# A change to a kernel

A Trainium2 kernel in raw Bass. Each change is traced through the code before it is run; then its result is given, and at the end why.

## The inputs

From the reference program:

~~~python
D_MODEL = 1024
BATCH = 1
SEQ = 1024
DEPTH = 2
RG_WIDTH = D_MODEL // 2
RG_BLOCKS = 8
RG_BLOCK = RG_WIDTH // RG_BLOCKS
CONV_WIDTH = 4
RG_C = 8.0
GLA_HEADS = 4
GLA_VDIM = D_MODEL // 2
GLA_KDIM = GLA_VDIM // 2
GLA_HK = GLA_KDIM // GLA_HEADS
GLA_HV = GLA_VDIM // GLA_HEADS
GLA_LOWRANK = 16
GLA_GATE_TAU = 16.0
GLA_CHUNK = 64
EVEN_IN = 2 * RG_WIDTH + 2 * GLA_KDIM + 2 * GLA_VDIM + GLA_LOWRANK
MIX_WIDTH = RG_WIDTH + GLA_VDIM
FOX_HEADS = 16
FOX_HD = D_MODEL // FOX_HEADS
FOX_BLOCK = 128
ODD_IN = 4 * D_MODEL + FOX_HEADS
D_FF = 4 * D_MODEL
N_EVEN = (DEPTH + 1) // 2
N_ODD = DEPTH // 2
ALPHA = (2 * DEPTH) ** 0.25
BETA = (8 * DEPTH) ** -0.25
LN_EPS = 1e-5
RMS_EPS = 1e-6
DEPTH_2 = 1
D_MIX = D_MODEL
D_A = D_MIX // 2
D_B = D_MIX - D_A
HEADS_A = 4
HEAD_DIM_A = D_A // HEADS_A
HEADS_B = 8
CHUNK = 128
CONV_B_WIDTH = 31
D_FF_2 = 2816
CONV_F_WIDTH = 3
D_IN = 2 * D_A + 2 * D_B
DEEPNORM_ALPHA = (2.0 * DEPTH_2) ** 0.25
_first_inputs = second_inputs
def setup_inputs(seed=0):
    out = dict(first_inputs(seed))
    for name, value in second_inputs(seed + 1).items():
        if name != "x":
            out[name + "_2"] = value
    return out
def setup_inputs(seed=0):
    import zlib
    import numpy as np
    out = dict(_drawn_inputs(seed))
    spreads = {}
    factors = {'ev_conv_b': 2.803,
     'ev_rg_ba': 44.453,
     'ev_rg_bx': 31.743,
     'ev_gla_w_up': 2.748,
     'ev_gla_b_up': 8.0,
     'ev_gla_norm_g': 6.141,
     'od_b_f': 32.28,
     'od_q_norm_g': 8.0,
     'od_k_norm_g': 8.0,
     'mlp_b1': 3.722,
     'mlp_b2': 2.675,
     'ln1_g_2': 2.69}
    for name, (base, spread) in spreads.items():
        noise = np.random.default_rng([zlib.crc32(name.encode()), seed]).standard_normal(out[name].shape)
        drawn = base * np.exp(spread * noise) if base else spread * noise
        out[name] = __import__('jax').numpy.asarray(drawn.astype(out[name].dtype))
    for name, factor in factors.items():
        out[name] = (out[name] * factor).astype(out[name].dtype)
    return out
~~~

## The kernel

This version passes the check below. Parts that the changes do not touch are left out, as marked.

~~~python
from contextlib import ExitStack, contextmanager
import numpy as np
import concourse.bass as bass
from concourse import mybir
F32 = mybir.dt.float32
F32R = mybir.dt.float32r
ALU = mybir.AluOpType
ACT = mybir.ActivationFunctionType
P = 128
D = 1024
SEQ = 1024
HALF = 512
NK = D // P
# ... lines 14 to 57 left out
    def done(self, ins):
        ins.then_inc(self.t.sem, 1)
        self.t.take()
# ... lines 61 to 68 left out
def param_rows(A):
# ... lines 70 to 72 left out
    out["ada_b"] = r(A["ada_b"].rearrange("l j n -> (l j n)"))
# ... lines 74 to 89 left out
        self.after = {}
# ... lines 91 to 206 left out
def build(nc, A, out):
    ctx = ExitStack()
    with ctx:
        base = 16512
        end = nc.sbuf_usable_end
        def at(name, shape, offset, dt=F32):
            size = int(np.prod(shape[1:])) * 4
            assert offset + size <= end, (name, offset + size, end)
            return nc.alloc_sbuf_tensor_at(name, shape, dt, offset=offset)
        KB = 1024
# ... lines 217 to 220 left out
        PV_W = 768
        names = {}
        def small(name, shape, dt=F32):
            nonlocal o
            t = at(name, shape, o, dt)
            names[name] = o
            o += (int(np.prod(shape[1:])) * 4 + 31) // 32 * 32
            return t
        PV = small("PV", [P, PV_W])
        VEC = small("VEC", [P, 29 * NK])
        MOD = small("MOD", [P, 4, 24])
        IDENT = small("IDENT", [P, P])
        ONES = small("ONES", [P, P])
        BLK = small("BLK", [P, P])
        MASKC = small("MASKC", [P, P])
        CS = small("CS", [P, NK])
        EPSL = small("EPSL", [P, 1])
        EPSR = small("EPSR", [P, 1])
        QKG = small("QKG", [P, 2])
        MASKA = small("MASKA", [P, P], F32R)
        MXT, NMX, RSUM, RINV = (small(n, [P, 16]) for n in ("MXT", "NMX", "RSUM", "RINV"))
        BF = small("BF", [16, 1])
        IDENTR = small("IDENTR", [P, P], F32R)
        RS = small("RS", [P, NT])
        BST8 = at("BST8", [P, NT, 12], base + 96 * KB + 4 * 656)
        MV8 = at("MV8", [P, NT, 2], base + 96 * KB + 4 * 752)
        WH = [at(f"WH{i}", [P, 1024], o + 8 * KB * i, F32R) for i in range(NSLOT)]
        WL = [at(f"WL{i}", [P, 1024], o + 8 * KB * i + 4 * KB, F32R) for i in range(NSLOT)]
        WR = [at(f"WR{i}", [P, 1024], o + 8 * KB * i + 4 * KB) for i in range(NSLOT)]
        RAW = [at(f"RAW{i}", [P, 1024], o + 4 * KB * i) for i in range(NRAW)]
        scr = {n: o + 8 * KB * (n + 1) for n in range(9)}
        WH.append(at("WHF", [P, P], scr[3] + 64 * KB, F32R))
        WL.append(at("WLF", [P, P], scr[3] + 64 * KB + 512, F32R))
        WR.append(at("WRF", [P, P], scr[3] + 64 * KB + 512))
        PS = nc.alloc_psum_tensor("PS", [P, 8 * HALF], F32)
        bank = lambda i, w=HALF: PS[:, i * HALF:i * HALF + w]
        sems = {}
        def S(name):
            if name not in sems:
                sems[name] = ctx.enter_context(nc.semaphore(name))
            return sems[name]
        prow = param_rows(A)
        pcol, r = {}, 0
        for n, ap in prow.items():
            pcol[n] = r
# ... lines 266 to 271 stand in the diff
        vcol = {}
        def vec(name, w=NK):
            if name not in vcol:
                vcol[name] = (sum(x for _, x in vcol.values()), w)
                assert vcol[name][0] + w <= 29 * NK
            a, w = vcol[name]
            return VEC[:, a:a + w]
        plan = Plan()
        view3 = lambda t, k: t[:, :].rearrange("p (k m) -> p k m", k=k)
        def cols(w, m0, width=P):
            return w.rearrange("(k p) m -> p k m", p=P)[:, :, bass.ds(m0, width)]
        def rows2(w, k0, n, m0, width):
            return w.rearrange("(k p) m -> p k m", p=P)[:, bass.ds(k0, n), m0:m0 + width]
        def tile_m(w, m0_of, width=P):
            if width == P:
                return lambda it, r: [(view3(r, NK), cols(w, m0_of(it)))]
            return lambda it, r: [(r[:, 0:NK * width].rearrange("p (k m) -> p k m", k=NK), cols(w, m0_of(it), width))]
        def tile_row(w, k_of):
            return lambda it, r: [(view3(r, 1), rows2(w, k_of(it), 1, 0, D))]
        def tile_t(w, k0, starts):
            w_ = 256 // len(starts)
            return lambda it, r: [(view3(r, 4)[:, :, i * w_:(i + 1) * w_],
                                   w.rearrange("(k p) m -> p k m", p=P)[:, k0:k0 + 4, bass.ds(s(it), w_)])
                                  for i, s in enumerate(starts)]
        ev_in, ev_out = A["ev_w_in"][0], A["ev_w_out"][0]
        od_in, od_out = A["od_w_in"][0], A["od_w_out"][0]
        def plan_even():
            tiles = []
            row = lambda r: (r[:, :], GROW[:, :])
            def tile(src, last, gate=None):
                tiles.append((src, EV_AT[last], len(tiles) % 3, gate))
            def column(m0, last):
                tile(tile_m(ev_in, lambda it: m0), last)
            def row_tile(k, last):
                tile(tile_row(ev_out, lambda it: k), last, row)
            for c in range(4):
                column(c * P, ("x", c, 1))
                column(c * P + RG, ("y", c, 1))
                if c:
                    row_tile(c - 1, ("r", c - 1, 15))
            q0, k0, v0, g0, z0 = 2 * RG, 2 * RG + 256, 2 * RG + 512, 2 * RG + 1024, 2 * RG + 1536
# ... lines 313 to 336 left out
        def plan_odd():
            vg = lambda p: [lambda it, p=p: p * P + 2 * D, lambda it, p=p: p * P + 3 * D]
            def tile(name, p, src, last, gate=None):
                odd_at[name, p] = len(odd_tiles)
                slot = FL_SLOT if name == "fl" else (len(odd_tiles) + 1) % 4
                odd_tiles.append((src, last, slot, gate))
# ... lines 343 to 363 left out
        def plan_spatial():
            w_in, w_out = A["w_in_2"], A["w_out_2"]
            tiles = []
            def tile(src, last):
                tiles.append((src, SP_AT[last], len(tiles) % 4))
# ... lines 369 to 392 left out
            tiles += [(lambda it, r, t=t: [(view3(r, 2), rows2(A["w_down_2"], it * 2, 2, t * 512, 512))],
                       28 + 4 * t + 3, 4 + t) for t in range(2)]
            plan.add("ffn", D_FF2 // 256, tiles, 24, lead=8)
        top = scr[8] + 20 * KB
        GROW = at("GROW", [P, D], top + 8 * KB)
        plan_even()
        plan.claim(range(3, 8))
        plan_mlp(0)
        plan_odd()
        plan_mlp(1)
        plan_spatial()
        plan.claim(range(4, 8))
        plan_ffn()
        PH = plan.phases
        SQ = [at(f"SQ{i}", [P, HALF], top + 2 * KB * i) for i in range(2)]
        rows_at = {1: (scr[8] + 16 * KB, top + 4 * KB), 2: (scr[8] - 4 * KB, scr[8]),
                   4: (scr[4] + 25088, scr[4] + 25088 + 4 * KB), 5: (top + 4 * KB, top + 8 * KB)}
        rows_at[3], rows_at[6] = rows_at[1], rows_at[5]
        XG = {n: at(f"XG{n}", [P, D], a) for n, (a, _) in rows_at.items()}
        XB = {n: at(f"XB{n}", [P, D], b) for n, (_, b) in rows_at.items()}
        PROW = at("PROW", [P, n_ptile, P], scr[3])
        ADM = [at(f"ADM{i}", [P, HALF], scr[8] + (16 + 2 * i) * KB) for i in range(2)]
        ADMS = at("ADMS", [P, 2, HALF], top + 4 * KB)
        HH = at("HH", [P, 4, HALF], scr[8], F32R)
        HL = at("HL", [P, 4, HALF], scr[8] + 8 * KB, F32R)
        FZ = at("FZ", [P, 4, 2 + HALF + 6], scr[6])
        FY = at("FY", [P, 4, HALF], scr[6] + 9 * KB)
        FH = at("FH", [P, 2, SEQ], scr[6] + 17 * KB, F32R)
        FL = at("FL", [P, 2, SEQ], scr[6] + 25 * KB, F32R)
        e0 = scr[3]
        XC = at("XC", [P, SEQ], e0)
        YG = [at(f"YG{i}", [P, SEQ], e0 + (8, 4)[i] * KB) for i in range(2)]
        GR = at("GR", [P, SEQ], e0 + 12 * KB)
        HS = at("HS", [P, SEQ], e0 + 12 * KB)
        GI = at("GI", [P, SEQ], e0 + 16 * KB)
        TH = at("TH", [P, SEQ], e0 + 20 * KB)
        AA = at("AA", [P, SEQ], e0 + 24 * KB)
        XR = at("XR", [P, 3 + SEQ], e0 + 28 * KB)
        MH = at("MH", [P, SEQ], e0 + 37 * KB, F32R)
        ML = at("ML", [P, SEQ], e0 + 41 * KB, F32R)
        ADR = [at(f"ADR{i}", [P, D], e0 + (33, 45, 49)[i] * KB) for i in range(3)]
# ... lines 434 to 440 stand in the diff
        ATT = at("ATT", [P, 2, NT, P], e0)
        ZL = at("ZL", [16, SEQ], e0 + 28 * KB)
        CHM = at("CHM", [P, HALF], e0 + 32 * KB)
        VT = at("VT", [P, NT, 256], e0 + 34 * KB)
        STT_ = at("STT", [P, 16, P], e0 + 42 * KB)
        GMH = [at(f"GMH{i}", [P, SEQ], e0 + (16, 20)[i] * KB, F32R) for i in range(2)]
        GML = [at(f"GML{i}", [P, SEQ], e0 + (24, 54)[i] * KB, F32R) for i in range(2)]
        OO = [at(f"OO{i}", [P, HALF], e0 + 50 * KB + 2 * KB * i) for i in range(2)]
        GSQ = [at(f"GSQ{i}", [P, HALF], (top, e0 + 58 * KB)[i]) for i in range(2)]
        GRS = at("GRS", [P, HALF], top + 2 * KB)
        MASKG = at("MASKG", [P, P], top + 4 * KB)
        WUP = at("WUP", [16, 256], top + 5 * KB)
        DEC = at("DEC", [P, 16], top + 6 * KB)
        d0 = scr[3]
        QH = at("QH", [P, SEQ], d0, F32R)
        QL = at("QL", [P, SEQ], d0 + 4 * KB, F32R)
        KH = at("KH", [P, SEQ], d0 + 8 * KB, F32R)
        KL = at("KL", [P, SEQ], d0 + 12 * KB, F32R)
        QT = at("QT", [P, SEQ], d0 + 16 * KB)
        KT = at("KT", [P, SEQ], d0 + 20 * KB)
        QSQ = [at(f"QSQ{i}", [P, HALF], d0 + 24 * KB + 2 * KB * i) for i in range(2)]
        VG = [at(f"VG{i}", [P, NT, 256], d0 + 28 * KB + 8 * KB * i) for i in range(2)]
        NF = [at(f"NF{i}", [P, SEQ], d0 + 44 * KB + 4 * KB * i) for i in range(2)]
        PR = [at(f"PR{i}", [P, SEQ], d0 + 52 * KB + 4 * KB * i) for i in range(2)]
        FE = at("FE", [16, SEQ], d0 + 52 * KB)
        FC = at("FC", [16, SEQ], d0 + 56 * KB)
        PT = at("PT", [P, SEQ], d0 + 60 * KB)
        MOH = at("MOH", [P, HALF], d0 + 64 * KB, F32R)
        MOL = at("MOL", [P, HALF], d0 + 66 * KB, F32R)
        s0 = scr[4]
        YB = [at(f"YB{i}", [P, CONV_PAD + SEQ], s0 + 4224 * i) for i in range(4)]
        CX = at("CX", [P, 4, HALF], s0 + 16896)
        VS = at("VS", [P, NT, 512], s0 + 25088)
        UU = at("UU", [P, 4, HALF], s0 + 41472)
        YT = at("YT", [P, 4, HALF], s0 + 49664)
        WST = at("WST", [P, 4, P], s0 + 57856)
        TY = at("TY", [P, 4, P], s0 + 59904)
        WSR = at("WSR", [P, 4, P], s0 + 59904)
        BROW = at("BROW", [1, 512], s0 + 61952)
        BST = at("BST", [P, 16, 6], s0 + 64000)
# ... lines 481 to 492 left out
        n_prow_dma = sum((pcol[n] + ap.shape[0] - 1) // P - pcol[n] // P + 1 for n, ap in prow.items())
        block = ctx.enter_context(nc.Block())
        @block.tensor
        def _(pe):
# ... lines 497 to 552 left out
            def out_item(b, tb, mh, parts, signal=None):
                o = PS[:, b * HALF:(b + 1) * HALF]
# ... lines 555 to 561 left out
                for h in halves:
                    for tb, mh in BY_BLOCK[h]:
                        c = slice(mh * HALF, (mh + 1) * HALF)
                        out_item(d_bank(), tb, mh, [(t[0][:, c], t[1][:, c], xh[:, half(h)], xl[:, half(h)])
                                                    for t, xh, xl in rows])
            def t_bank(key):
                i = T_AT[key]
                before = T_BEFORE[i]
                if before is not None and before[0] == "u":
                    pe.wait_ge(S(f"u_ready{before[2]}"), NK * before[1] + before[3] + 1)
                elif before is not None:
                    pe.wait_ge(S("t_free"), T_AT[before] + 1)
                return bank(T_BANK[i])
            def t_u(n, h, *ks):
                for k in ks:
                    if n:
                        pe.wait_ge(S("xh"), 8 * (n - 1) + 4 * h + 4)
                    b = t_bank(("u", n, h, k))
                    for t in range(4):
                        mm = pe.transpose(b[:, t * P:(t + 1) * P], X[:, 4 * h + t, k * P:(k + 1) * P], IDENT[:, :])
                    mm.then_inc(S("t_done"), 1)
            def t_vector(key, v):
                b = t_bank(key)
                k0 = key[2] % 2 * 4
                for k in range(4):
                    mm = pe.matmul(b[:, k * P:(k + 1) * P], v[:, k0 + k:k0 + k + 1].broadcast_to([P, P]), IDENT[:, :],
                                   start=True, stop=True, skip_group_check=True)
                mm.then_inc(S("t_done"), 1)
            def t_rows(n, *js):
                for j in js:
                    v = (pv("ln2_g_2", 0, NK), pv("ln2_b_2", 0, NK)) if n == 6 else (vec(f"xg{n}"), vec(f"xb{n}"))
                    t_vector(("x", n, j), v[j // 2])
            def t_gate(g):
                for j in range(2):
                    t_vector(("g", g, j), MOD[:, g, 16:24])
            def ada_columns(sums, col, b=7):
                ada_sum.take()
                for i, s in enumerate(sums):
                    mm = pe.matmul(bank(b)[:, col(i)], s, ONES[:, 0:1], start=True, stop=True,
                                   skip_group_check=True)
                mm.then_inc(S("ada_done"), 1)
# ... lines 603 to 618 stand in the diff
                tiles = [(WH[t[2]], WL[t[2]]) for t in ph["tiles"]]
                def up(i, h, fresh=None):
                    if h == 0:
                        w_ready.take()
                    u_item(tiles[i], h, fresh=fresh)
                def down(quad, h, first, take=0):
                    banks = [d_bank() for _ in quad]
                    for q in range(2):
                        if first:
                            h_ready.take(2)
                        if take:
                            w_ready.take(take)
                        for b, (tb, mh) in zip(banks, quad):
                            x = slice((tb % 4) * P, (tb % 4 + 1) * P)
                            t = tiles[4 + 2 * mh + q]
                            for k in range(2):
                                c = slice(k * HALF, (k + 1) * HALF)
                                i = 2 * q + k
                                last = i == 3
                                pe.matmul(bank(b), HH[:, i, x], t[0][:, c], start=(i == 0), stop=False)
                                pe.matmul(bank(b), HL[:, i, x], t[0][:, c], start=False, stop=False)
                                mm = pe.matmul(bank(b), HH[:, i, x], t[1][:, c], start=False, stop=last)
                            if last:
                                mm.then_inc(done, 1)
                def columns(it, j):
                    ada_columns([ADMS[:, j, i * P:(i + 1) * P] for i in range(4)],
                                lambda i: bass.ds(it * 4 + (24 * j + i), 1))
                q0, q1 = BY_COLUMN[0][0:4], BY_COLUMN[0][4:8]
                up(0, 0, fresh=n)
                t_rows(n, 0, 1)
                up(1, 0)
                t_rows(n, 2, 3)
                up(2, 0)
                t_u(n, 1, 0, 1)
                up(3, 0)
                t_u(n, 1, 2, 3)
                down(q0, 0, True, 1)
                t_u(n, 1, 4, 5)
                down(q1, 0, False, 1)
                t_u(n, 1, 6, 7)
                up(0, 1, fresh=n)
                for i in range(1, 4):
                    up(i, 1)
                down(BY_COLUMN[1][0:4], 1, True)
                down(BY_COLUMN[1][4:8], 1, False)
                if l == 0:
                    pe.wait_ge(S("t_free"), T_AT["u", 1, 1, 7] + 1)
                pairs = [(w_ready, 8), (a_free, 8), (d_free, 16), (h_ready, 8)] + ([(ada_sum, 2)] if l == 0 else [])
                with rounds(pe, 6, *pairs) as it:
                    for h in range(2):
                        for i in range(4):
                            up(i, h)
                        for g in range(2):
                            down(BY_COLUMN[h][4 * g:4 * g + 4], h, g == 0, 1 - h)
                            if g == 0 and l == 0:
                                columns(it, h)
                for i in range(4):
                    up(i, 0)
                w_ready.take(4)
                down(BY_BLOCK[0][0:4], 0, True)
                down(BY_BLOCK[0][4:8], 0, False)
                if l == 0:
                    pe.wait_ge(S("mod_ready"), 5)
                up(0, 1)
                up(1, 1)
                t_u(n + 1, 0, 0, 1)
                up(2, 1)
                t_u(n + 1, 0, 2, 3)
                up(3, 1)
                t_u(n + 1, 0, 4, 5)
                down(BY_BLOCK[1][0:4], 1, True)
                t_u(n + 1, 0, 6, 7)
                down(BY_BLOCK[1][4:8], 1, False)
            h_ready = Tally(pe, S("h_ready"), 2)
            def even():
                ph, turn_w = PH["even"], [0]
                def tile():
                    turn_w[0] += 1
                    return w_tile(ph, turn_w[0] - 1)
                def first_x(k):
# ... lines 699 to 704 stand in the diff
                            pe.wait_ge(S("x_in1"), 16)
                        t_u(0, 1, k - 4)
                def first_y(k):
                    if k >= 4:
                        t_u(0, 1, k)
                def gate_row(k):
                    if k == 3:
                        pe.wait_ge(S("mod_ready"), 3)
                        t_gate(0)
                def gates(c):
                    for h in range(2):
                        pe.wait_ge(S("xc_ready"), 2 * c + h + 1)
                        pe.wait_ge(S("wg_in"), 64 * (c + 1))
                        for w in (WGA, WGX):
                            b = a_bank()
                            pe.matmul(bank(b), w[:, :], XC[:, half(h)], start=True, stop=True).then_inc(done, 1)
                def rows(c):
                    t = tile()
                    pe.wait_ge(S("m_ready"), c + 1)
                    out_rows([(t, MH, ML)])
                def mod_columns(r):
                    pe.wait_ge(S("t_free"), T_AT["g", 0, 1] + 1)
                    ada_columns(blocks(ADRS[r % 2]), lambda i: slice(8 * r - 8 + i, 8 * r - 7 + i))
                for c in range(4):
                    x, y = tile(), tile() if c else None
                    if c == 0:
                        u_item(x, 0, fresh=0, between=first_x)
                        y = tile()
                        u_item(y, 0, between=first_y)
                        u_item(x, 1, fresh=0)
                        u_item(y, 1)
                    else:
                        u_item(x, 0)
                        u_item(y, 0)
                        if c == 1:
                            ada_columns(blocks(ADRS[0]), lambda i: slice(16 + i, 17 + i), 5)
                        u_item(x, 1, between=gate_row if c == 1 else None)
                        u_item(y, 1)
                    gates(c)
                    if c:
# ... lines 745 to 751 left out
                for p in range(2):
# ... lines 753 to 769 left out
                    for g in range(2):
                        b = d_bank()
                        for t in range(4):
                            mm = pe.transpose(PS[:, b * HALF + t * P:b * HALF + (t + 1) * P],
                                              B[4][:, (4 * g + t) * P:(4 * g + t + 1) * P], IDENT[:, :])
                        mm.then_inc(done, 1)
                    for hh in range(2):
                        r = slice(64 * hh, 64 * hh + 64)
                        for g in range(2):
                            b = d_bank()
                            for t in range(4):
                                c = slice((4 * g + t) * P, (4 * g + t + 1) * P)
                                mm = pe.matmul(PS[:, b * HALF + t * P:b * HALF + (t + 1) * P],
# ... lines 783 to 785 left out
                    def states(t):
                        for e in range(2):
                            b = d_bank()
                            r = slice(64 * e, 64 * e + 64)
                            for i in range(2):
                                mm = pe.matmul(PS[:, b * HALF + i * 256:b * HALF + (i + 1) * 256],
# ... lines 792 to 794 left out
                    def mixed(u):
# ... lines 796 to 798 left out
                        for t in range(4 * h, 4 * h + 4):
                            o = PS[:, b * HALF + (t % 4) * P:b * HALF + (t % 4 + 1) * P]
                            pe.matmul(o, VT[:, t, hh * P:(hh + 1) * P], ATT[:, hh, t, :],
                                      start=(t % 4 == 0), stop=False, skip_group_check=True)
                        for n in range(8 * h, 8 * h + 8):
                            o = PS[:, b * HALF + (n % 8) * 64:b * HALF + (n % 8 + 1) * 64]
# ... lines 805 to 825 left out
                    pe.wait_ge(S("mod_ready"), 4)
# ... lines 827 to 846 left out
            def odd(fresh):
# ... lines 848 to 919 left out
                def scores(n):
# ... lines 921 to 928 left out
                    for c in range(0, w, HALF):
                        e = min(c + HALF, w)
                        o = PS[:, c:e]
# ... lines 932 to 934 left out
                    pe.matmul(PS[:, q], IDENTR[:, :], MASKA[:, :],
                              start=False, stop=True, skip_group_check=True).then_inc(S("od_s"), 1)
                def turn_probs(n):
# ... lines 938 to 941 left out
                    for s in range(tb + 1):
                        if s == 4 and WIDE[n]:
                            pe.wait_ge(S("od_ptd"), WIDE[n])
                        mm = pe.transpose(PS[:, 2 * HALF + s * P:2 * HALF + (s + 1) * P],
                                          PR[n % 2][:, s * P:(s + 1) * P], IDENT[:, :])
# ... lines 947 to 961 left out
                def turn_out(p, g):
# ... lines 963 to 965 left out
                    for t in range(4):
                        mm = pe.transpose(PS[:, 7 * HALF + t * P:7 * HALF + (t + 1) * P],
                                          VG[p % 2][:, 4 * g + t, P:2 * P], IDENT[:, :])
# ... lines 969 to 1036 left out
            def spatial(fresh):
# ... lines 1038 to 1046 left out
                def t_conv(h, *ts):
# ... lines 1048 to 1050 left out
                    for t in ts:
                        b = t_bank(("c", h, t))
                        for c in range(4):
                            mm = pe.transpose(b[:, c * P:(c + 1) * P], CX[:, c, t * P:(t + 1) * P], IDENT[:, :])
                        mm.then_inc(S("t_done"), 1)
                def t_back(h, *cs):
                    pe.wait_ge(S("lb_n"), h + 1)
                    pe.wait_ge(S("sp_cx"), 6 + 2 * h)
                    for c in cs:
                        b = t_bank(("d", h, c))
                        for t in range(4):
                            mm = pe.transpose(b[:, t * P:(t + 1) * P], YT[:, t, c * P:(c + 1) * P], IDENT[:, :])
                        mm.then_inc(S("t_done"), 1)
                def mix(h):
                    pe.wait_ge(S("va_n"), h + 1)
                    for c in range(4):
                        b = sp_d_bank()
                        for t in range(4):
                            mm = pe.matmul(PS[:, b * HALF + t * P:b * HALF + (t + 1) * P],
# ... lines 1070 to 1081 left out
                def t_mix():
                    pe.wait_ge(S("sp_in"), 16)
                    b = t_bank(("w", 0))
                    for hh in range(4):
                        mm = pe.transpose(b[:, hh * P:(hh + 1) * P], WSR[:, hh, :], IDENT[:, :])
# ... lines 1087 to 1206 left out
        def _(act):
# ... lines 1208 to 1213 left out
            col = lambda t, j: t[:, j:j + 1]
            def a_bank():
                gd.take()
                turn[0] += 1
                return bank((turn[0] - 1) % NA)
            def settle():
                act.sem_inc(S("act_turn"), 1)
            def free(ins):
                ins.then_inc(S("a_free"), 1)
                mine.skip()
            ada_step = Tally(act, S("ada_step"), 6 * NK)
            ada_row = lambda l, j, k, n: A["ada_w"][l, j].rearrange("(k p) m -> p k m", p=P)[:, k:k + n, :]
            def block_stds(h):
                act.wait_ge(S("nv"), nv_done[0] + 1)
                nv_done[0] += 1
                act.activation(RS[:, 4 * h:4 * h + 4], MV8[:, 4 * h:4 * h + 4, 1], ACT.Sqrt, bias=EPSL[:, :])\
                    .then_inc(S("ns"), 1)
            nv_done = [0]
            def t_take(key):
                act.wait_ge(S("t_done"), T_AT[key] + 1)
                return bank(T_BANK[T_AT[key]])
            def t_u(n, h, *ks):
                ug, ub = (MOD[:, 0, 8:16], MOD[:, 0, 0:8]) if n == 0 else norm_vec(n)
                for k in ks:
                    b = t_take(("u", n, h, k))
                    act.activation(UH[:, k, half(h)], b, ACT.Identity, bias=col(ub, k), scale=col(ug, k))
                    act.activation(b, b, ACT.Identity, bias=col(ub, k), scale=col(ug, k)).then_inc(S("t_free"), 1)
            def t_rows(n, *js):
                for j in js:
                    b = t_take(("x", n, j))
                    act.activation((XG, XB)[j // 2][n][:, half(j % 2)], b, ACT.Copy).then_inc(S("t_free"), 1)
            def t_gate(g):
                for j in range(2):
                    b = t_take(("g", g, j))
                    act.activation(GROW[:, half(j)], b, ACT.Copy).then_inc(S("t_free"), 1)
            act.sem_inc(S("a_free"), NA)
            ev_wa, ev_wx = A["ev_rg_wa"][0], A["ev_rg_wx"][0]
            def gate_blocks(c):
                for w, t in ((ev_wa, WGA), (ev_wx, WGX)):
                    for i in range(2):
# ... lines 1254 to 1260 stand in the diff
                at_row = 0
                while at_row < ap.shape[0]:
                    r = pcol[n] + at_row
# ... lines 1264 to 1279 stand in the diff
            chain.done(act.activation(le, le, ACT.Exp, scale=-1.0))
            act.activation(ll, le, ACT.Ln, bias=1.0).then_inc(S("lam_e"), 1)
            def even():
                go = Tally(act, S("gla_o"))
                def ev_bank(key):
                    gd.wait_at(EV_AT[key] + 1)
                    turn[0] += 1
                    return bank((turn[0] - 1) % NA)
                def issue(*js):
                    for j in js:
                        if j >= 3:
                            act.wait_ge(S("ada_step"), 2 * NK + j - 2)
                        r, k = j // NK, j % NK
                        src = A["ada_w"][0, 0 if r == 0 else 1].rearrange("(k p) m -> p k m", p=P)
                        m = 2 * D if r == 0 else (r - 1) * D
                        act.dma_start(ADR[j % 3][:, :], src[:, k, m:m + D]).then_inc(S(f"ada_in{j % 3}"), 16)
                def xr(c, h):
                    b = ev_bank(("x", c, h))
                    if c and h == 0:
                        act.wait_ge(S("xc_ready"), 2 * c)
                        act.wait_ge(S("rg_gx"), c)
                    act.activation(XR[:, 3 + h * HALF:3 + (h + 1) * HALF], b, ACT.Copy)
                    free(act.activation(XC[:, half(h)], b, ACT.Identity, bias=pv("ev_conv_b", c),
                                        scale=pv("ev_conv_w", 12 + c)))
                def yr(c, h):
                    b = ev_bank(("y", c, h))
                    free(act.activation(YG[c % 2][:, half(h)], b, ACT.Gelu_apprx_tanh))
                def gates(c):
                    if c == 0:
                        act.wait_ge(S("lam_ready"), 1)
                    else:
                        act.wait_ge(S("m_ready"), c)
                    for h in range(2):
                        free(act.activation(GR[:, half(h)], ev_bank(("ga", c, h)), ACT.Sigmoid, bias=pv("ev_rg_ba", c)))
                        free(act.activation(GI[:, half(h)], ev_bank(("gx", c, h)), ACT.Sigmoid, bias=pv("ev_rg_bx", c)))
                    mine.wait_at(0)
                    act.activation(AA[:, :], GR[:, :], ACT.Exp, scale=vec("lam8", 4)[:, c:c + 1])
                    chain.done(act.activation(TH[:, :], GR[:, :], ACT.Tanh, scale=vec("lam8n", 4)[:, c:c + 1]))
                    act.activation(HS[:, :], AA[:, :], ACT.Square).then_inc(S("rg_a"), 1)
                def root(c):
                    act.wait_ge(S("rg_th"), c + 1)
                    act.activation(TH[:, :], TH[:, :], ACT.Sqrt).then_inc(S("rg_a"), 1)
                def high(c):
                    if c:
                        gd.wait_at(EV_AT["r", c - 1, 15] + 1)
                    act.wait_ge(S("rg_hs"), c + 1)
                    act.activation(MH[:, :], HS[:, :], ACT.Copy).then_inc(S("rg_a"), 1)
# ... lines 1327 to 1334 stand in the diff
                issue(0, 1, 2)
                t_u(0, 1, 0, 1, 2, 3)
                xr(0, 0)
                t_u(0, 1, 4, 5, 6, 7)
                yr(0, 0)
                issue(3)
                xr(0, 1)
                issue(4)
                yr(0, 1)
                issue(5)
                gates(0)
                issue(6, 7)
                scale_x(0, 1, 2, 3)
                root(0)
                issue(8)
                scale_x(4, 5, 6, 7)
                issue(9, 10)
                for c, late, wide, end in ((1, (11, 12), (13, 14, 15, 16), (17,)), (2, (18, 19), (20, 21, 22, 23), (24,)),
                                           (3, (25, 26), (27, 28, 29), (30,))):
                    gate_blocks(c)
                    xr(c, 0)
                    yr(c, 0)
                    high(c - 1)
                    xr(c, 1)
                    if c == 1:
                        t_gate(0)
                    yr(c, 1)
                    issue(*late)
                    gates(c)
                    issue(*wide)
                    root(c)
                    issue(*end)
                act.wait_ge(S("xc_ready"), 8)
                for h in range(2):
                    free(act.activation(ZL[:, half(h)], ev_bank(("z", h))[0:16], ACT.Copy))
                high(3)
                act.wait_ge(S("rg_gx"), 4)
                act.wait_ge(S("m_ready"), 4)
                issue(31)
                for p in range(2):
                    for h in range(2):
# ... lines 1376 to 1382 left out
                    for m, t, s in (("q", B[5], 0.125), ("k", B[6], 1.0)):
                        for h in range(2):
                            free(act.activation(t[:, half(h)], ev_bank((m, p, h)), ACT.Copy, scale=s))
# ... lines 1386 to 1390 left out
                    for t in range(NT):
                        free(act.activation(VT[:, t, :], ev_bank(("v", p, t))[:, 0:256], ACT.Copy))
# ... lines 1393 to 1396 left out
                    def square(u):
# ... lines 1398 to 1400 left out
                        act.activation(OO[u % 2][:, :], b, ACT.Copy)
# ... lines 1402 to 1409 left out
                    def high_o(u):
                        go.take()
                        act.activation(GMH[u % 2][:, half(u // 2)], OO[u % 2][:, :], ACT.Copy).then_inc(S("gmh"), 1)
# ... lines 1413 to 1430 left out
            def mlp(l):
                n = 1 + 2 * l
                def relu(it, h, i):
# ... lines 1434 to 1437 left out
                    b1 = PV[:, bass.ds(it * 4 + (pcol["mlp_b1"] + 32 * l + i), 1)]
# ... lines 1439 to 1491 left out
            def odd():
# ... lines 1493 to 1506 left out
                def evict(p, u):
# ... lines 1508 to 1511 left out
                    if u >= 8:
# ... lines 1513 to 1515 left out
                        act.activation(VG[p % 2][:, u - 8, :], b[:, 0:256], ACT.Copy).then_inc(af, 1)
                    elif u % 2 == 0:
# ... lines 1518 to 1523 left out
                        act.activation((QT, KT)[u // 4][:, half(i % 2)], b, ACT.Copy)
# ... lines 1525 to 1529 left out
                def round_qk(p, e):
# ... lines 1531 to 1536 left out
                    for th, t in ((QH, QT), (KH, KT)):
                        act.activation(th[r, :], t[r, :], ACT.Copy).then_inc(S("od_hi"), 1)
# ... lines 1539 to 1551 left out
                def turned(N):
# ... lines 1553 to 1556 left out
                    act.activation(PT[:, 0:w4], bank(2, w4), ACT.Copy).then_inc(S("od_pta"), 1)
                def out_hi(p, g):
                    act.wait_ge(S("od_b7"), 18 * p + 9 * g + 1)
                    act.activation(MOH[:, :], bank(7), ACT.Copy).then_inc(S("od_mh"), 1)
# ... lines 1561 to 1635 left out
            def spatial():
# ... lines 1637 to 1663 left out
                def conv_out(c0, h):
                    act.wait_ge(S("sp_tap"), CONV_B * (c0 + 4 * h + 2))
                    for c in (c0, c0 + 1):
                        act.activation(CX[:, c, :], bank(4 + c), ACT.Copy).then_inc(S("sp_cx"), 1)
                def conv_rows(*ts):
                    for t in ts:
                        act.activation(YT[:, t, :], t_take(("c", 0, t)), ACT.Copy).then_inc(S("t_free"), 1)
# ... lines 1671 to 1692 left out
                def round_mix(h):
                    for c in range(4):
                        act.wait_ge(S("sp_ty"), 4 * h + c + 1)
                        act.activation(UH[:, c, half(h)], UU[:, c, :], ACT.Copy).then_inc(S("smh"), 1)
# ... lines 1697 to 1701 left out
                act.activation(WST[:, :, :], t_take(("w", 0)).rearrange("p (h t) -> p h t", h=4), ACT.Copy)\
# ... lines 1703 to 1705 left out
                act.activation(TY[:, :, :], t_take(("s", 0)).rearrange("p (h t) -> p h t", h=4), ACT.Copy)\
# ... lines 1707 to 1752 left out
            def ffn():
# ... lines 1754 to 1756 left out
                def evict(g, h, between={}):
                    for m in range(4):
# ... lines 1759 to 1761 left out
                        ch = lambda n, r: PV[:, bass.ds(g * 2 + (pcol[n] + 44 * r + (m if m < 2 else 20 + m)), 1)]
                        act.activation(FZ[:, m, 2:2 + HALF], b, ACT.Copy)
# ... lines 1764 to 1771 left out
                    for m in range(2):
                        fp.take()
                        act.activation(FH[:, m, half(h)], FY[:, m, :], ACT.Copy).then_inc(S("fh"), 1)
# ... lines 1775 to 1801 left out
        def _(dve):
# ... lines 1803 to 1889 left out
            def modulation(l, src, a=0, b=24):
                ad = pv("ada_b", 24 * l + a, b - a)
                tt(MOD[:, l, a:b], src, ad, ALU.add)
# ... lines 1893 to 1906 left out
            def first_modulation(g):
# ... lines 1908 to 1910 left out
                tt(MOD[:, 0, sh], b[:, 0:4], pv("ada_b", 4 * g, 4), ALU.add)
                tt(MOD[:, 0, sc], b[:, 4:8], pv("ada_b", 8 + 4 * g, 4), ALU.add)
                ts(MOD[:, 0, sc], MOD[:, 0, sc], 1.0, None, ALU.add)
                dve.sem_inc(S("mod_ready"), 1)
# ... lines 1915 to 1917 left out
            dve.wait_ge(S("pv_ready"), 1)
# ... lines 1919 to 1937 left out
            def even():
# ... lines 1939 to 2017 left out
                dve.sem_inc(S("mod_ready"), 1)
# ... lines 2019 to 2036 left out
                for p in range(2):
# ... lines 2038 to 2046 left out
                    if p == 0:
                        dve.wait_ge(S("ada_done"), 6)
                        modulation(1, bank(7)[:, 0:24])
                        dve.sem_inc(S("mod_ready"), 1)
# ... lines 2051 to 2110 left out
            def mlp(l):
# ... lines 2112 to 2151 left out
                if l == 0:
# ... lines 2153 to 2155 left out
                    dve.sem_inc(S("mod_ready"), 1)
# ... lines 2157 to 2183 left out
            def odd():
# ... lines 2185 to 2205 left out
                def scores(N):
# ... lines 2207 to 2215 left out
                    dve.tensor_tensor_reduce(out=PR[N % 2][:, 0:w], in0=PS[:, 0:w],
# ... lines 2217 to 2221 left out
                def turned(N):
# ... lines 2223 to 2228 left out
                    dve.tensor_copy(PT[:, HALF:w], PS[:, 3 * HALF:3 * HALF + w - HALF]).then_inc(S("od_ptd"), 1)
# ... lines 2230 to 2449 left out
            def ffn():
# ... lines 2451 to 2456 left out
                def gate_half(g, h, between={}):
                    gd.skip(4)
                    for m in range(4):
                        af.take()
                        w = lambda r: PV[:, bass.ds(g * 2 + (pcol["conv_f_w_2"] + 44 * r + (m if m < 2 else 20 + m)), 1)]
# ... lines 2462 to 2528 left out
        def _(sp):
            xin = A["x"].rearrange("a (t p) d -> p (a t) d", p=P)
            ada = A["ada_w"][0, 0].rearrange("(k p) m -> p k m", p=P)
            def first_columns(g):
                for k in range(NK):
                    src = ada[:, k, 0:2 * D].rearrange("p (a b c) -> p a b c", a=2, b=2)[:, :, g, :]
                    sp.dma_start(ADS[g][k // 4][:, k % 4, :].rearrange("p (a c) -> p a c", a=2), src)\
# ... lines 2536 to 2544 left out
            for ph in plan.order:
                T = len(ph["tiles"])
                if ph["items"] == 0:
                    for (src, _, slot, _), (name, v) in zip(ph["tiles"], ph["first"]):
                        sp.wait_ge(S(name), v)
                        sp.sem_inc(S("load_turn"), 1)
                        for dst, ap in src(0, WR[slot]):
                            sp.dma_start(dst, ap).then_inc(S(f"raw_in{slot}"), 16)
# ... lines 2553 to 2555 left out
                def load(it):
                    for j, (src, _, _, _) in enumerate(ph["tiles"]):
                        if j == 2 and ph["name"] == "even":
                            first_columns(1)
                            sp.dma_start(X[:, 4:8, :], xin[:, 4:8, :]).then_inc(S("x_in1"), 16)
                            for dst, a in small_loads:
                                sp.dma_start(dst, a).then_inc(S("bf_in"), 16)
                            for dst, a in norm_loads:
                                sp.dma_start(dst, a).then_inc(S("lna_in"), 16)
# ... lines 2565 to 2572 left out
                        for dst, ap in src(0 if it is None else it, RAW[j % NRAW]):
                            sp.dma_start(dst, ap).then_inc(S(f"land_in{j % NRAW}"), 16)
# ... lines 2575 to 2588 left out
        def _(pool):
            chain = Chain(pool, S("pool_chain"))
            pool.memset(PROW[:, n_ptile - 1, :], 0.0).then_inc(S("prow_zero"), 1)
            for t, v in ((IDENT, 0.0), (ONES, 1.0), (MASKC, 1.0), (MASKG, 1.0),
# ... lines 2593 to 2596 left out
            ins = pool.affine_select(out=IDENT[:, :], in_=IDENT[:, :], compare_op=ALU.not_equal, fill=1.0, base=0,
# ... lines 2598 to 2620 left out
            for ph in plan.order:
                T = len(ph["tiles"])
                def split(it):
                    for j, (src, _, slot, gate) in enumerate(ph["tiles"]):
# ... lines 2625 to 2628 left out
                        if ph["items"]:
                            r = RAW[j % NRAW]
                            parts = src(0, r)
# ... lines 2632 to 2640 left out
                        else:
                            r = WR[slot]
                            parts = src(0, r)
                            raw[slot].take(16 * len(parts))
                        pool.sem_inc(S("split_turn"), 1)
                        if gate is not None:
                            if it is None and ph["name"] in gates:
                                pool.wait_ge(S("t_free"), T_AT["g", gates[ph["name"]], 1] + 1)
                            dst, g = gate(r)
                            gated.done(pool.tensor_tensor(dst, dst, g, ALU.mult))
                            pool.sem_inc(S("split_turn"), 1)
                        n = sum(int(np.prod(d.shape[1:])) for d, _ in parts)
# ... lines 2653 to 2674 left out
_INS = ["x", "c", "ada_w", "ada_b", "ln_g", "ln_b", "ev_w_in", "ev_conv_w", "ev_conv_b", "ev_rg_wa", "ev_rg_ba",
# ... lines 2676 to 2680 left out
_OUTS = [((1, 1024, 1024), "float32")]
def kernel(**inputs):
# ... lines 2683 to 2688 left out
    for name in _INS:
        a = _np.ascontiguousarray(inputs[name])
        arrays[f"in_{name}_dram"] = a
        aps[name] = nc.dram_tensor(f"in_{name}_dram", a.shape, _mybir.dt.from_np(a.dtype), kind="ExternalInput").ap()
    shape, dtype = _OUTS[0]
    out = nc.dram_tensor("out_0_dram", shape, _mybir.dt.from_np(_np.dtype(dtype)), kind="ExternalOutput").ap()
# ... lines 2695 to 2697 left out
~~~

## The check

Each version is built for the chip and then run in the instruction-level simulator with its race detector on. The run must end, and the outputs must be finite and agree with the reference within bounds. A version can fail by a data race, a semaphore race, a deadlock, NaN or inf, wrong values, a read of memory that it has not written, or a refusal by the build. The simulator fills memory that was never written with NaN and refuses most reads of bytes that still belong to an earlier tile.

## Change 1, to the kernel above

~~~diff
--- before.py
+++ after.py
@@ -266,6 +266,7 @@
             r += ap.shape[0]
         n_prow = r
         n_ptile = (n_prow + P - 1) // P
+        N_FIRST = prow["c"].shape[0] + prow["ada_b"].shape[0]
         assert n_ptile * P <= PV_W and n_prow <= 656
         def pv(name, j=0, w=1):
             return PV[:, pcol[name] + j:pcol[name] + j + w]
@@ -434,7 +435,6 @@
         WGA = at("WGA", [P, P], e0 + 53 * KB)
         WGX = at("WGX", [P, P], e0 + 53 * KB + 512)
         ADRS = [at(f"ADRS{i}", [P, D], (e0 + 54 * KB, top)[i]) for i in range(2)]
-        CROW = at("CROW", [NK, P], e0 + 3 * KB)
         ADS = [[at(f"ADS{g}{i}", [P, 4, D], base + (32 * (i + 1) + 16 * g) * KB) for i in range(2)] for g in range(2)]
         ADSS = [ADRS[1], GROW]
         B = [at(f"B{i}", [P, SEQ], e0 + 4 * KB * i) for i in range(7)]
@@ -603,16 +603,20 @@
             pe.sem_inc(S("o_done"), 2)
             pe.wait_ge(S("consts"), 1)
             pe.wait_ge(S("c_in"), 16)
-            pe.transpose(bank(4, NK), CROW[:, :], IDENT[0:NK, 0:NK]).then_inc(S("ct_done"), 1)
-            pe.wait_ge(S("prow_in"), 16 * n_prow_dma)
-            for i in range(n_ptile):
-                mm = pe.transpose(PS[:, 6 * HALF + i * P:6 * HALF + (i + 1) * P], PROW[:, i, :], IDENT[:, :])
-            mm.then_inc(S("pv_done"), 1)
+            pe.transpose(bank(4, NK), PROW[0:NK, 0, :], IDENT[0:NK, 0:NK]).then_inc(S("ct_done"), 1)
+            pe.wait_ge(S("adab_in"), 16)
+            pe.transpose(bank(5)[:, P:P + N_FIRST], PROW[0:N_FIRST, 0, :], IDENT[0:N_FIRST, 0:N_FIRST]).then_inc(S("ct_done"), 1)
+            pe.wait_ge(S("pv_ready"), 1)
             blocks = lambda t: [t[:, i * P:(i + 1) * P] for i in range(NK)]
             ada_columns(blocks(ADSS[0]), lambda i: slice(i, i + 1), 5)
-            pe.wait_ge(S("pv_ready"), 1)
             pe.wait_ge(S("x_in0"), 16)
             t_u(0, 0, 0, 1, 2, 3)
+            pe.wait_ge(S("prow_in"), 16 * (n_prow_dma - 2))
+            pe.wait_ge(S("mod_ready"), 1)
+            for i in range(n_ptile):
+                o = PS[:, 4 * HALF + (i + i // 3) * P:4 * HALF + (i + i // 3 + 1) * P]
+                mm = pe.transpose(o, PROW[:, i, :], IDENT[:, :])
+            mm.then_inc(S("pv_done"), 1)
             def mlp(l):
                 n = 1 + 2 * l
                 ph = PH[f"mlp{l}"]
@@ -699,6 +703,7 @@
                     if k < 4:
                         t_u(0, 0, 4 + k)
                         if k == 3:
+                            pe.wait_ge(S("pv_ready"), 2)
                             ada_columns(blocks(ADSS[1]), lambda i: slice(8 + i, 9 + i), 5)
                     else:
                         if k == 4:
@@ -1254,7 +1259,6 @@
                         act.dma_start(t[64 * i:64 * i + 64, 64 * i:64 * i + 64],
                                       w[bass.ds(2 * c + i, 1), :, :].rearrange("a p n -> (a p) n"))\
                             .then_inc(S("wg_in"), 16)
-            act.dma_start(CROW[:, :], prow["c"]).then_inc(S("c_in"), 16)
             act.wait_ge(S("prow_zero"), 1)
             rest = []
             for n, ap in prow.items():
@@ -1264,16 +1268,23 @@
                     k = min(ap.shape[0] - at_row, P - r % P)
                     rest.append((PROW[r % P:r % P + k, r // P, :], ap[at_row:at_row + k, :]))
                     at_row += k
-            for dst, src in rest[:10]:
+            act.dma_start(*rest[0]).then_inc(S("c_in"), 16)
+            act.dma_start(*rest[1]).then_inc(S("adab_in"), 16)
+            for dst, src in rest[2:10]:
                 act.dma_start(dst, src).then_inc(S("prow_in"), 16)
             act.wait_ge(S("ct_done"), 1)
             act.activation(CS[:, :], bank(4, NK), ACT.Silu).then_inc(S("cs_ready"), 1)
+            act.wait_ge(S("ct_done"), 2)
+            act.activation(PV[:, NK:N_FIRST], bank(5)[:, P + NK:P + N_FIRST], ACT.Copy).then_inc(S("pv_ready"), 1)
             for dst, src in rest[10:]:
                 act.dma_start(dst, src).then_inc(S("prow_in"), 16)
             act.wait_ge(S("consts"), 1)
             act.activation(IDENTR[:, :], IDENT[:, :], ACT.Copy).then_inc(S("ident_r"), 1)
+            act.wait_ge(S("mod_ready"), 1)
+            t_u(0, 0, 0, 1, 2, 3)
             act.wait_ge(S("pv_done"), 1)
-            chain.done(act.activation(PV[:, 0:n_ptile * P], PS[:, 6 * HALF:6 * HALF + n_ptile * P], ACT.Copy))
+            act.activation(PV[:, N_FIRST:3 * P], bank(4)[:, N_FIRST:3 * P], ACT.Copy)
+            chain.done(act.activation(PV[:, 3 * P:6 * P], bank(5)[:, P:4 * P], ACT.Copy))
             act.sem_inc(S("pv_ready"), 1)
             lam, le, ll = pv("ev_rg_lam", 0, 4), vec("le", 4), vec("ll", 4)
             chain.done(act.activation(le, lam, ACT.Abs))
@@ -1327,8 +1338,6 @@
                 def scale_x(*ts):
                     for t in ts:
                         act.activation(X[:, t, :], X[:, t, :], ACT.Copy, scale=ALPHA_1).then_inc(S("x_ready"), 1)
-                act.wait_ge(S("mod_ready"), 1)
-                t_u(0, 0, 0, 1, 2, 3)
                 act.wait_ge(S("mod_ready"), 2)
                 t_u(0, 0, 4, 5, 6, 7)
                 gate_blocks(0)
~~~

### Trace

1. The diff in order.
 - N_FIRST is added: the rows of `c` plus the rows of `ada_b`.
 - CROW is dropped.
 - PE prologue: the transpose of `c` now reads PROW[0:NK, 0]. A second transpose of N_FIRST rows goes to bank 5 from column P, on `adab_in`. The full parameter transposes move from banks 6 and 7 to banks 4 and 5, after `t_u(0, 0, 0..3)`.
 - `first_x(3)` gains a wait for `pv_ready` 2.
 - ACT: rest[0] and rest[1] get their own semaphores (`c_in`, `adab_in`). A copy of PV[:, NK:N_FIRST] raises `pv_ready` to 1. `t_u(0, 0, 0..3)` moves up out of `even()`. The big PV copy splits in two, from bank 4 and bank 5.

2. N_FIRST. `ada_b` is flattened "(l j n)". With DEPTH 2, two j and 3·1024 columns it holds 12288 values, which is 96 rows of 128. `c` has 1024 values, so 8 rows. N_FIRST = 104. The line `PV[:, NK:N_FIRST]` needs `c` at rows 0:8 and `ada_b` at 8:104. The opening lines of `param_rows` are left out, but line 73 is near its head, which fits. Both pieces lie inside tile 0 (104 < 128), so neither DMA splits: rest[0] is `c` and rest[1] is `ada_b`.

3. Are the rows landed before the first reads? `pe.wait_ge(S("c_in"), 16)` covers PROW[0:8, 0], one DMA with a full count of 16. `pe.wait_ge(S("adab_in"), 16)` covers rows 8:104. Each semaphore has a single DMA, and the Trainium skill on DMA says the full 16 means all data landed. The remaining DMAs number n_prow_dma − 2: eight in `rest[2:10]`, the others in `rest[10:]`. The wait `16 * (n_prow_dma - 2)` matches that total, so no intermediate count is trusted.

4. Bank 4 and bank 5 in the early part. PE writes bank 4 columns 0:8, then bank 5 columns 128:232. ACT reads bank 4 for the Silu after `ct_done` 1 and bank 5 after `ct_done` 2. Could PE write bank 5 again during that ACT read? Its next write there is `ada_columns(..., 5)`, placed after `pe.wait_ge(S("pv_ready"), 1)`, and that increment rides on the reading activation itself. The access is ordered. Operands: 104 partitions in, 104 columns out, with identity IDENT[0:104, 0:104]; the shapes agree.

5. Is there a cycle? PE issues `t_u(0, 0, 0..3)`, then waits for `mod_ready` 1. DVE needs `ada_done` and `pv_ready` 1 for that; both come earlier in the streams of PE and ACT. ACT sends all `rest[10:]` DMAs before its wait for `mod_ready` 1, so `prow_in` completes. ACT then does its `t_u`, waits for `pv_done`, copies, and raises `pv_ready` to 2. PE waits for that value only in `first_x(3)`. The printed waits close without a ring.

6. ACT's moved `t_u(0, 0, ...)` uses MOD[:, 0, 8:16] and MOD[:, 0, 0:8] at columns k = 0..3. `first_modulation(0)` writes slices `sh` and `sc`, four columns each, before its `mod_ready` increment. The two removed lines in `even()` are therefore replaced. The DVE lines after its `pv_ready` 1 wait are left out, so whether one of them reads a later PV column too early cannot be decided here.

7. The late transposes by hand. `o = PS[:, 4 * HALF + (i + i // 3) * P : ...]`, with HALF = 512 and P = 128.
 - i = 0: offset 2048 + 0, bank 4 columns 0:128.
 - i = 1: bank 4 columns 128:256.
 - i = 2: bank 4 columns 256:384.
 - i = 3: i + i // 3 = 4, offset 2048 + 512 = 2560, which is bank 5 columns 0:128.
 - i = 4: slot 5, bank 5 columns 128:256.
 - i = 5: slot 6, bank 5 columns 256:384.
 No transpose crosses a bank.

8. The reads. `PV[:, N_FIRST:3 * P]` takes bank 4 columns 104:384, which hold tiles 0 to 2: correct. `PV[:, 3 * P:6 * P]` takes `bank(5)[:, P:4 * P]`, columns 128:512. So PV 384:512 receives tile 4 instead of tile 3, PV 512:640 receives tile 5 instead of tile 4, and PV 640:768 receives bank 5 columns 384:512. Does something else shift the writes by P? `bank` is `PS[:, i * HALF:i * HALF + w]`, with no shift. The mismatch of one tile stands.

9. Is n_ptile 6? The assertion allows n_prow up to 656, PV_W is 768, and the copy spans 6·P; that fits 6. If it were 5, the same shift would leave even more columns wrong, so the finding does not depend on it.

10. What is in bank 5 columns 384:512? Printed PE writes before this point are columns 0:8 (`ada_columns`), 128:232 (the early transpose) and 0:384 (step 7). The four `t_u` transposes fill banks given by T_BANK, which is left out. Bank 5 is an unlikely member, since it holds ada columns across those very transposes. So columns 384:512 were never written and hold the NaN fill. ACT's Copy reads them and puts NaN into PV 640:768. The old version drew all columns from transposes, and `pool.memset(PROW[:, n_ptile - 1, :], 0.0)` made even the tail finite.

11. Side effect: i = 3 overwrites bank 5 columns 0:8, the first modulation sums. DVE has read them before `mod_ready` 1, which PE awaited. The next ada columns, 8:16, are written after `pv_ready` 2, behind ACT's reads. No race follows from the printed lines.

12. Weighing. On every schedule, PV from column 384 on is displaced by a tile, and its last 128 columns come from PSUM that nothing wrote. The NaN arrives in that ACT copy, before any output could be compared, so it precedes the wrong values. The forecast is NaN on the way; naming it as a read of unwritten memory is the close second, and merely wrong finite values the third should those columns hold old data.

Verdict before the run: it produces NaN or inf (chance of passing: 4 in 100).

### Result

The version read memory that it had not written, or went out of bounds.

~~~text
RuntimeError: Attempt to read data for psum tensor PS (id: 1) accessed memory that's partially uninitialized
~~~

## Trying a fix

Steps 7, 8 and 10 found it: the partially uninitialized part of psum tensor PS is bank 5 columns 384:512, read by the second PV copy. `i + i // 3` skips one slot; the gap from bank 4 column 384 to bank 5 column 128 needs two.

~~~diff
--- before.py
+++ after.py
@@ -615,5 +615,5 @@
             pe.wait_ge(S("mod_ready"), 1)
             for i in range(n_ptile):
-                o = PS[:, 4 * HALF + (i + i // 3) * P:4 * HALF + (i + i // 3 + 1) * P]
+                o = PS[:, 4 * HALF + (i + 2 * (i // 3)) * P:4 * HALF + (i + 2 * (i // 3) + 1) * P]
                 mm = pe.transpose(o, PROW[:, i, :], IDENT[:, :])
             mm.then_inc(S("pv_done"), 1)
~~~

Tiles 3, 4 and 5 now fill bank 5 columns 128:256, 256:384 and 384:512, exactly what the second copy reads, and the ada columns from 0 stay untouched. The early `ada_b` transpose is overwritten only after its reader has raised `pv_ready`. This rests on n_ptile being 6, which is likely. What remains is a hidden second fault, such as a left-out DVE line that reads late PV columns after `pv_ready` 1. Chance of passing: 88 in 100.

The patched version passed the check.

The pass confirms that the one write index was the fault. The fault is cured with no wait added and no part of the change given up. The forecast's "likely" about n_ptile is settled: only 6 tiles fill that read. The left-out DVE lines showed no fault here; the patched version was not run on a chip.

## Why change 1 failed

The deciding rule, that PSUM which nothing has written may not be read, comes from the check; the addresses come from the code. Before the change, the loop wrote from `6 * HALF + i * P` and the copy read `n_ptile * P` columns from the same start, so the two ranges were equal by construction.

A chip would be harmed too (not run): PV 384:512 would take tile 4, PV 512:640 tile 5, and PV 640:768 stale bytes, or 0.0 in the first kernel of a fresh process, since the Trainium skill on PSUM says that data persists across executes.

The trace in hindsight. The fault was found, but not the kind of failure: NaN was forecast, and the checker refused the read instead. Steps 7 and 8 decided it; their columns recount correctly. Step 10 is false in "puts NaN into PV 640:768", and step 12 in "The NaN arrives in that ACT copy": the read was refused, so no NaN went on. Step 10's exclusion of bank 5 from the banks of the four `t_u` transposes was a guess about left-out lines; the message and the pass support it. Step 9 is false in "even more columns wrong": with 5 tiles more of the columns read would be unwritten, but the wrong part of PV is 384:768 at most in either case. Step 6's doubt about left-out DVE reads closes for the simulator only. Step 11's overwrite of columns 0:8 is absent from the patched version.

To carry over. When a change moves a block of tiles and leaves a gap in it, expand the write index for the first tile after the gap and for the last tile, and compare their columns with the slice the consumer reads.
